# A change to a kernel

A Trainium2 kernel in Tile. Each change is traced through the code before it is run; then its result is given, and at the end why.

## The inputs

From the reference program:

~~~python
D_MODEL = 1024
BATCH = 1
SEQ = 256
DEPTH = 1
FOX_HEADS = 8
FOX_HEAD_DIM = 64
FOX_WIDTH = FOX_HEADS * FOX_HEAD_DIM
RET_HEADS = 4
RET_HEAD_DIM = 128
RET_WIDTH = RET_HEADS * RET_HEAD_DIM
MIX_WIDTH = FOX_WIDTH + RET_WIDTH
D_FF = 4 * D_MODEL
Q_BLOCK = 128
RET_CHUNK = 128
ROPE_BASE = 10000.0
EPS = 1e-6
N_MOD = 6
IN_COLS = 4 * FOX_WIDTH + FOX_HEADS + 4 * RET_WIDTH
DEPTH_2 = 2
NSA_HEADS = 8
NSA_KV_GROUPS = 2
NSA_HPG = NSA_HEADS // NSA_KV_GROUPS
NSA_HEAD_DIM = 64
NSA_WIDTH = NSA_HEADS * NSA_HEAD_DIM
NSA_KV_WIDTH = NSA_KV_GROUPS * NSA_HEAD_DIM
NSA_N_KV = 6
CMP_BLOCK = 32
CMP_STRIDE = 16
SEL_BLOCK = 64
SEL_TOP_N = 16
WINDOW = 512
NSA_QBLOCK = 64
POOL_WINDOWS = (2, 4, 8, 16)
POOL_GROUPS = len(POOL_WINDOWS)
POOL_WIDTH = D_MODEL - NSA_WIDTH
POOL_GROUP_DIM = POOL_WIDTH // POOL_GROUPS
A_IN = NSA_WIDTH + NSA_N_KV * NSA_KV_WIDTH + 3 * NSA_HEADS + POOL_WIDTH
GLA_HEADS = 4
GLA_KEY_WIDTH = D_MODEL // 2
GLA_VAL_WIDTH = D_MODEL
GLA_GATE_RANK = 16
def setup_inputs(seed=0):
    out = dict(first_inputs(seed))
    for name, value in second_inputs(seed + 1).items():
        if name != "x":
            out[name + "_2"] = value
    return out
def setup_inputs(seed=0):
    import zlib
    import numpy as np
    out = dict(_drawn_inputs(seed))
    spreads = {}
    factors = {'q_norm_gain': 8.0,
     'k_norm_gain': 8.0,
     'fox_out_gain': 8.0,
     'ret_out_gain': 7.239,
     'a_cmp_pos_2': 7.672,
     'a_cmp_b1_2': 54.69,
     'c_gate_b_2': 5.543}
    for name, (base, spread) in spreads.items():
        noise = np.random.default_rng([zlib.crc32(name.encode()), seed]).standard_normal(out[name].shape)
        drawn = base * np.exp(spread * noise) if base else spread * noise
        out[name] = __import__('jax').numpy.asarray(drawn.astype(out[name].dtype))
    for name, factor in factors.items():
        out[name] = (out[name] * factor).astype(out[name].dtype)
    return out
~~~

## The kernel

This version passes the check below. Parts that the changes do not touch are left out, as marked.

~~~python
import math
from contextlib import ExitStack
import numpy as np
import concourse.bass as bass
import concourse.tile as tile
from concourse import mybir
from concourse._compat import with_exitstack
F32 = mybir.dt.float32
F32R = mybir.dt.float32r
BF16 = mybir.dt.bfloat16
U8 = mybir.dt.uint8
AF = mybir.ActivationFunctionType
ALU = mybir.AluOpType
AX = mybir.AxisListType
PSUM = bass.MemoryType.PSUM
P = 128
D = 1024
KT = 8
ALPHA = 4 ** 0.25
EPS = 1e-6
LN_EPS = 1e-5
NEG = -1e30
UNIT = 1088
C_ID, C_TRI, C_ONE, C_BTRI, C_SUF, C_MASK, C_GLA = (128 * i for i in range(7))
C_CMPA = 896
C_CMPM = C_CMPA + 32
C_END = C_CMPM + 32
V_C = 0
V_BADA = V_C + 8
V_GMIX = V_BADA + 48
V_GQ = V_GMIX + 8
V_GK = V_GQ + 1
V_BF = V_GK + 1
V_LN = V_BF + 8
V_PSC = V_LN + 64
V_NG = V_PSC + 4
V_POS = V_NG + 8
V_B1 = V_POS + 32
V_END = V_B1 + 2
@with_exitstack
def net(ctx: ExitStack, tc: tile.TileContext, a: dict, out: bass.AP):
    nc = tc.nc
    nc.scalar.preload_act_table_set("natural_log_exp_and_others")
    one = ctx.enter_context(tc.tile_pool(name="one", bufs=1))
    wp = ctx.enter_context(tc.tile_pool(name="wp", bufs=1))
    sp = ctx.enter_context(tc.tile_pool(name="sp", bufs=1))
    ps = ctx.enter_context(tc.tile_pool(name="ps", bufs=1, space=PSUM))
    uid = [0]
    def nm(s):
        uid[0] += 1
        return f"{s}_{uid[0]}"
    def b4(dt=F32, s="b4"):
        return sp.tile([P, 1056], dt, tag="b4", bufs=10, name=nm(s))[:, :1024]
    def b2(dt=F32, s="b2"):
        return sp.tile([P, 512], dt, tag="b2", bufs=10, name=nm(s))
    def aug():
        return sp.tile([P, 1056], F32, tag="b4", bufs=10, name=nm("aug")).rearrange("p (j h n) -> p j h n", j=2, h=8)
    def sm(n, s="sm", dt=F32, p=P):
        return sp.tile([P, n], dt, tag="sm%d" % (32 if n <= 32 else 128), bufs=24 if n <= 32 else 5, name=nm(s))[:p]
    def xt(s="x"):
        return sp.tile([P, 1024], F32, tag="x", bufs=4, name=nm(s))
    def actT(s):
        return sp.tile([P, KT, 256], F32R, tag="actT", bufs=4, name=nm(s))
    def bankA(s="pa"):
        return ps.tile([P, 512], F32, tag="A", bufs=6, name=nm(s))
    def bankT(s="pt"):
        return ps.tile([P, 512], F32, tag="T", bufs=2, name=nm(s))
    V, S, G, T = nc.vector, nc.scalar, nc.gpsimd, nc.tensor
    def tt(o, x, y, op, e=None):
        (e or V).tensor_tensor(o, x, y, op=op)
    def mm(o, l, r, start, stop):
        T.matmul(o, l, r, start=start, stop=stop)
    def mm3(o, lhs, rhs, start, stop):
        (lh, ll), (rh, rl) = lhs, rhs
        mm(o, lh, rl, start, False)
        mm(o, ll, rh, False, False)
        mm(o, lh, rh, False, stop)
    cst = one.tile([P, C_END], F32, name="cst")
    vec = one.tile([P, V_END], F32, name="vec")
    xin = [xt("x0"), xt("x1")]
    nc.sync.dma_start(vec, a["vec"])
    for t in range(2):
        nc.sync.dma_start(xin[t], a["x"][t * P:(t + 1) * P, :])
    nc.sync.dma_start(cst, a["cst"])
    ident = cst[:, C_ID:C_ID + P]
    tri = cst[:, C_TRI:C_TRI + P]
    ones = cst[:, C_ONE:C_ONE + P]
    identb = one.tile([P, P], BF16, name="identb")
    maskb = one.tile([P, P], BF16, name="maskb")
    glam = one.tile([P, P], U8, name="glam")
    G.tensor_copy(identb, ident)
    G.tensor_copy(maskb, cst[:, C_MASK:C_MASK + P])
    G.tensor_copy(glam, cst[:, C_GLA:C_GLA + P])
    def load(src, n, ada=False):
        raw = wp.tile([P, 1024 if ada else UNIT], F32, tag="rada" if ada else "raw", bufs=2 if ada else 3, name=nm("raw"))
        nc.sync.dma_start(raw[:, :n], src)
        return raw[:, :n]
    def unit(src, n, e=None):
        raw = load(src, n)
        hi = wp.tile([P, UNIT], F32R, tag="wh", bufs=7, name=nm("wh"))[:, :n]
        lo = wp.tile([P, UNIT], F32R, tag="wl", bufs=7, name=nm("wl"))[:, :n]
        S.copy(hi, raw)
        tt(lo, raw, hi.bitcast(F32), ALU.subtract, e)
        return hi, lo
    def rstd(v, n):
        y = sm(n, "rs")
        w = sm(n, "rw")
        S.activation(w, v, AF.Ln)
        S.activation(y, w, AF.Exp, scale=-0.5)
        if n == 1:
            V.tensor_scalar(w, y, y, v, op0=ALU.mult, op1=ALU.mult)
        else:
            tt(w, y, y, ALU.mult)
            tt(w, w, v, ALU.mult)
        V.tensor_scalar(w, w, -0.5, 1.5, op0=ALU.mult, op1=ALU.add)
        r = sm(n, "rr")
        tt(r, y, w, ALU.mult)
        return r
    def bc(v, n):
        return v.unsqueeze(2).to_broadcast([v.shape[0], v.shape[1], n])
    def g3(x, k):
        return x.rearrange("p (k n) -> p k n", k=k)
    def transposes(src, n=4):
        pt = bankT()
        for i in range(n):
            T.transpose(pt[:, i * P:(i + 1) * P], src[:, i * P:(i + 1) * P], ident)
        return pt
    def split_T(src, t, hi, lo, g=None, b=None, k0=0, nk=8):
        for h in range(nk // 4):
            pt = g3(transposes(src[:, h * 512:(h + 1) * 512]), 4)
            ks = slice(k0 + 4 * h, k0 + 4 * h + 4)
            ho, lo_ = hi[:, ks, t * P:(t + 1) * P], lo[:, ks, t * P:(t + 1) * P]
            if g is None:
                S.copy(ho, pt)
                tt(lo_, pt, ho.bitcast(F32), ALU.subtract)
                continue
            h32 = g3(b2(s="h32"), 4)
            tt(h32, pt, bc(g[:, ks], P), ALU.mult)
            if b is not None:
                tt(h32, h32, bc(b[:, ks], P), ALU.add)
            S.copy(ho, h32)
            tt(lo_, h32, ho.bitcast(F32), ALU.subtract)
    def pair(hi, lo, k, t):
        return hi[:, k, t * P:(t + 1) * P], lo[:, k, t * P:(t + 1) * P]
    class Units:
        def __init__(self, src, idx, ncol, nk):
            self.src, self.idx, self.ncol, self.nk, self.got = src, idx, ncol, nk, {}
        def get(self, k):
            u = k // self.nk
            if u not in self.got:
                hi, lo = unit(self.src[self.idx + u, :, :self.nk * self.ncol], self.nk * self.ncol)
                self.got[u] = (g3(hi, self.nk), g3(lo, self.nk))
            hi, lo = self.got[u]
            return hi[:, k % self.nk], lo[:, k % self.nk]
    def proj_ts(h, us, t):
        acc = bankA("pj")
        for k in range(KT):
            mm3(acc[:, :us.ncol], pair(*h, k, t), us.get(k), k == 0, k == KT - 1)
        return acc
    def proj_ws(h, src, idx):
        acc = bankA("pw")
        for j in range(2):
            hi, lo = unit(src[idx + j, :, :1024], 1024)
            hi, lo = g3(hi, KT), g3(lo, KT)
            o = acc[:, j * 256:(j + 1) * 256]
            for k in range(KT):
                mm(o, hi[:, k], h[1][:, k], k == 0, False)
                mm(o, lo[:, k], h[0][:, k], False, False)
                mm(o, hi[:, k], h[0][:, k], False, k == KT - 1)
        return g3(acc, 2)
    cs = one.tile([P, 8], F32, name="cs")
    e8 = sm(8)
    S.activation(e8, vec[:, V_C:V_C + 8], AF.Exp, scale=-1.0)
    V.tensor_scalar(e8, e8, 1.0, None, op0=ALU.add)
    r8 = sm(8)
    V.reciprocal(r8, e8)
    tt(cs, vec[:, V_C:V_C + 8], r8, ALU.mult)
    modb = one.tile([P, 32], F32, name="modb")
    for i, j in enumerate((0, 1, 3, 4)):
        V.tensor_scalar(modb[:, i * 8:(i + 1) * 8], vec[:, V_BADA + j * 8:V_BADA + j * 8 + 8],
                        1.0 if j in (1, 4) else 0.0, None, op0=ALU.add)
    modc = one.tile([P, 32], F32, name="modc")
    def rms_scale(x, t):
        junk = b4(s="sq")
        ss = sm(1)
        S.activation(junk, x, AF.Square, accum_out=ss)
        v = sm(1)
        V.tensor_scalar(v, ss, 1.0 / D, EPS, op0=ALU.mult, op1=ALU.add)
        return rstd(v, 1)
    xnT = [b4(s="xnT") for _ in range(2)]
    for t in range(2):
        r = rms_scale(xin[t], t)
        xn = b4(s="xn")
        V.tensor_scalar(xn, xin[t], r, None, op0=ALU.mult)
        for h in range(2):
            pt = transposes(xn[:, h * 512:(h + 1) * 512])
            V.tensor_copy(xnT[t][:, h * 512:(h + 1) * 512], pt)
    hA = (actT("hAh"), actT("hAl"))
    ffw = one.tile([P, 64], F32, name="ffw")
    nc.sync.dma_start(ffw, a["w_ff"])
    accs = {}
    ffp = bankT("ffp")
    for kb in range(KT):
        raws = [load(a["w_ada_m"][kb, i], 1024, True) for i in range(2)]
        accA = sm(256, "ada")
        for k in range(KT):
            w = g3(raws[k // 4], 4)[:, k % 4]
            if k == 0:
                V.tensor_scalar(accA, w, cs[:, 0:1], None, op0=ALU.mult)
            else:
                V.scalar_tensor_tensor(accA, w, cs[:, k:k + 1], accA, op0=ALU.mult, op1=ALU.add)
        pm = bankT("pm")
# ... lines 213 to 215 left out
            tt(modc[:, j * 8 + kb:j * 8 + kb + 1], pm[:, j:j + 1], modb[:, j * 8 + kb:j * 8 + kb + 1], ALU.add)
        h32 = sm(256, "h32")
        for t in range(2):
            S.activation(h32[:, t * P:(t + 1) * P], xnT[t][:, kb * P:(kb + 1) * P], AF.Identity,
                         scale=modc[:, 8 + kb:9 + kb], bias=modc[:, kb:kb + 1])
        S.copy(hA[0][:, kb], h32)
        tt(hA[1][:, kb], h32, hA[0][:, kb].bitcast(F32), ALU.subtract)
        wa = unit(a["w_in_a"][kb, :, :1024], 1024, G)
        wb = unit(a["w_in_a"][kb, :, 1024:1536], 512)
        cols = [(w[0][:, c * 512:(c + 1) * 512], w[1][:, c * 512:(c + 1) * 512])
                for w, n in ((wa, 2), (wb, 1)) for c in range(n)]
        for t in range(2):
            for c in range(3):
                if kb == 0:
                    accs[t, c] = bankA("acc")
                mm3(accs[t, c], pair(*hA, kb, t), cols[c], kb == 0, kb == KT - 1)
            mm(ffp[:, t * 8:t * 8 + 8], h32[:, t * P:(t + 1) * P], ffw[:, kb * 8:kb * 8 + 8], kb == 0 and t == 0,
               kb == KT - 1 and t == 1)
    def ada_vec(i):
        acc = b4(s="ada")
        for k in range(KT):
            raw = load(a["w_ada_r"][i, k], 1024, True)
            if k == 0:
                V.tensor_scalar(acc, raw, cs[:, 0:1], None, op0=ALU.mult)
            else:
                V.scalar_tensor_tensor(acc, raw, cs[:, k:k + 1], acc, op0=ALU.mult, op1=ALU.add)
        return acc
    def gate_bc(i, j):
        acc = ada_vec(i)
        for h in range(2):
            row = b2(s="row")[0:1]
            nc.sync.dma_start(row, a["b_gate"][j:j + 1, h * 512:(h + 1) * 512])
            tt(acc[0:1, h * 512:(h + 1) * 512], acc[0:1, h * 512:(h + 1) * 512], row, ALU.add)
        g = b4(s="gate")
        for h in range(2):
            pt = bankT("pg")
            mm(pt, ones, acc[:, h * 512:(h + 1) * 512], True, True)
            S.copy(g[:, h * 512:(h + 1) * 512], pt)
        return g
    def mod_cols(i, j):
        acc = ada_vec(i)
        pt = bankT("pm")
        for k in range(KT):
            mm(pt[:, k:k + 1], acc[:, k * P:(k + 1) * P], ones[:, 0:1], True, True)
        tt(modc[:, j * 8:j * 8 + 8], pt[:, :8], modb[:, j * 8:j * 8 + 8], ALU.add)
    gq = one.tile([P, 1], F32, name="gq")
# ... lines 262 to 264 left out
    def fox_in(t):
        z = sm(8)
        tt(z, ffp[:, t * 8:t * 8 + 8], vec[:, V_BF:V_BF + 8], ALU.add)
        w = sm(8)
        S.activation(w, z, AF.Abs)
        S.activation(w, w, AF.Exp, scale=-1.0)
        S.activation(w, w, AF.Ln, bias=1.0)
        lf = one.tile([P, 8], F32, name=f"logf{t}")
        V.scalar_tensor_tensor(lf, z, 0.0, w, op0=ALU.min, op1=ALU.subtract)
        logf[t] = lf
        ss = sm(16)
        for j in range(2):
            sq = b2(s="sq")
            S.activation(sq, accs[t, j], AF.Square)
            V.tensor_reduce(ss[:, j * 8:j * 8 + 8], g3(sq, 8), axis=AX.X, op=ALU.add)
        v = sm(16)
        V.tensor_scalar(v, ss, 1.0 / 64, EPS, op0=ALU.mult, op1=ALU.add)
        r = rstd(v, 16)
        pc = bankT("cum")
        mm(pc[:, :8], tri, lf, True, t == 0)
        if t == 1:
            mm(pc[:, :8], ones, logf[0], False, True)
        res = aug()
        for j in range(2):
            x = res[:, j]
            G.memset(x[:, :, 64 + j], 1.0)
            if j == 0:
                V.tensor_copy(x[:, :, 65], pc[:, :8])
            else:
                V.tensor_scalar(x[:, :, 64], pc[:, :8], -1.0, None, op0=ALU.mult)
            tt(x[:, :, 0:64], g3(accs[t, j], 8), bc(r[:, j * 8:j * 8 + 8], 64), ALU.mult)
        fv[t] = b2(s="fv")
        S.copy(fv[t], accs[t, 2])
        for j, (d, g) in enumerate(((fqT, gq), (fkT, vec[:, V_GK:V_GK + 1]))):
            d[t] = b4(s="fT")
            for h in range(2):
                pt = bankT("fpt")
                for i in range(4):
                    T.transpose(pt[0:66, i * P:(i + 1) * P], res[:, j, 4 * h + i, :], ident)
                S.activation(d[t][0:66, h * 512:(h + 1) * 512], pt[0:66, :], AF.Identity, scale=g[0:66])
    mixed = (actT("mxh"), actT("mxl"))
    gmix = vec[:, V_GMIX:V_GMIX + 8]
    def sigmoid(src, s):
        o = b2(s=s)
        S.activation(o, src, AF.Exp, scale=-1.0)
        S.activation(o, o, AF.Ln, bias=1.0)
        S.activation(o, o, AF.Exp, scale=-1.0)
        return o
    def fox_core(t):
        nk = t + 1
        hb = 4 // nk
        rs = sm(8)
        o = bankA("fo")
        for b in range(8 // hb):
            lg = bankA("lg")
            lg4 = lg.rearrange("p (h k n) -> p h k n", h=hb, k=nk)
            for i in range(hb):
                h = b * hb + i
                for k in range(nk):
                    mm(lg4[:, i, k], fqT[t][0:66, h * P:(h + 1) * P], fkT[k][0:66, h * P:(h + 1) * P], i + k == 0, False)
            mm(lg4[:, :, t], identb, maskb[:, None, :].to_broadcast([P, hb, P]), False, True)
            nmx = sm(4)
            V.tensor_reduce(nmx[:, :hb], g3(lg, hb), axis=AX.X, op=ALU.max, negate=True)
            p = b2(s="p")
            for i in range(hb):
                h = b * hb + i
                S.activation(g3(p, hb)[:, i], g3(lg, hb)[:, i], AF.Exp, bias=nmx[:, i:i + 1],
                             accum_out=rs[:, h:h + 1])
            pt = transposes(p)
            pT = b2(s="pT")
            V.tensor_copy(pT, pt)
            for i in range(hb):
                h = b * hb + i
                for k in range(nk):
                    j = i * nk + k
                    mm(o[:, h * 64:(h + 1) * 64], pT[:, j * P:(j + 1) * P], fv[k][:, h * 64:(h + 1) * 64],
                       k == 0, k == t)
        ri = sm(8)
        V.reciprocal(ri, rs)
        sq = b2(s="sq")
        S.activation(sq, o, AF.Square)
        ss = sm(8)
        V.tensor_reduce(ss, g3(sq, 8), axis=AX.X, op=ALU.add)
        tt(ss, ss, ri, ALU.mult)
        tt(ss, ss, ri, ALU.mult)
        V.tensor_scalar(ss, ss, 1.0 / 64, EPS, op0=ALU.mult, op1=ALU.add)
        r = rstd(ss, 8)
        tt(r, r, ri, ALU.mult)
        fo = b2(s="fo")
        tt(g3(fo, 8), g3(o, 8), bc(r, 64), ALU.mult)
        return fo
    def fox_out(t, fo, fog):
        tt(fo, fo, sigmoid(fog, "sf"), ALU.mult)
        split_T(fo, t, *mixed, g=gmix, k0=0, nk=4)
    rope = b2(s="rope")
    nc.sync.dma_start(rope, a["rope"])
    dec = b4(s="dec")
    nc.sync.dma_start(dec, a["dec"])
    rT, rv = {}, {}
    def ret_rope(t, j, acc):
        cosf = rope[:, t * 256:t * 256 + P][:, None, :].to_broadcast([P, 4, P])
        sinf = rope[:, t * 256 + P:t * 256 + 2 * P]
        x = g3(acc, 4)
        o, w = b2(s="rp"), b2(s="rw")
        tt(g3(o, 4), x, cosf, ALU.mult)
        for h in range(2):
            d, s_ = slice(h * 64, h * 64 + 64), slice(64 - h * 64, 128 - h * 64)
            tt(g3(w, 4)[:, :, d], x[:, :, s_], sinf[:, d][:, None, :].to_broadcast([P, 4, 64]), ALU.mult)
        tt(o, o, w, ALU.add, G)
        pt = transposes(o)
        rT[t, j] = b2(s="rT")
        S.copy(rT[t, j], pt)
    def ret_core(t):
        sts = []
        for m in range(t + 1):
            st = bankA("st")
            for h in range(4):
                hs = slice(h * P, (h + 1) * P)
                mm(st[:, hs], rT[m, 1][:, hs], rT[t, 0][:, hs], True, True)
            sb = b2(s="st")
            tt(g3(sb, 4), g3(st, 4), g3(dec, 4)[:, :, (t - m) * P:(t - m + 1) * P], ALU.mult)
            sts.append(sb)
        o = bankA("ro")
        for h in range(4):
            hs = slice(h * P, (h + 1) * P)
            for m in range(t + 1):
                mm(o[:, hs], sts[m][:, hs], rv[m][:, hs], m == 0, m == t)
        return head_rms(o, 4, 1.0 / P, EPS)
    def head_rms(o, nh, inv, eps):
        sq = b2(s="sq")
        S.activation(sq, o, AF.Square)
        ss = sm(nh)
        V.tensor_reduce(ss, g3(sq, nh), axis=AX.X, op=ALU.add)
        V.tensor_scalar(ss, ss, inv, eps, op0=ALU.mult, op1=ALU.add)
        r = rstd(ss, nh)
        ro = b2(s="ro")
        tt(g3(ro, nh), g3(o, nh), bc(r, 512 // nh), ALU.mult)
        return ro
    def ret_out(t, ro, rg):
        s = sigmoid(rg, "sr")
        tt(s, s, rg, ALU.mult)
        tt(ro, ro, s, ALU.mult)
        split_T(ro, t, *mixed, g=gmix, k0=4, nk=4)
    for t in range(2):
        fox_in(t)
    grp = [Units(a["w_in_b"], 4 * i, 512, 2) for i in range(5)]
    fo, ro = {}, {}
    for j in range(2):
        for t in range(2):
            acc = proj_ts(hA, grp[j], t)
            ret_rope(t, j, acc)
        fo[j] = fox_core(j)
    for t in range(2):
        acc = proj_ts(hA, grp[2], t)
        rv[t] = b2(s="rv")
        S.copy(rv[t], acc)
    gm = gate_bc(0, 0)
    for t in range(2):
        ro[t] = ret_core(t)
    mod_cols(1, 2)
    mod_cols(2, 3)
    for t in range(2):
        fox_out(t, fo[t], proj_ts(hA, grp[3], t))
    for t in range(2):
        ret_out(t, ro[t], proj_ts(hA, grp[4], t))
    def out_part(src, m, ks):
        us = [unit(src[k], 1024) for k in ks]
        for t in range(2):
            acc = [bankA("wo") for _ in range(2)]
            for (hi, lo), k in zip(us, ks):
                for c in range(2):
                    cs_ = slice(c * 512, (c + 1) * 512)
                    mm3(acc[c], pair(*m, k, t), (hi[:, cs_], lo[:, cs_]), k == ks[0], k == ks[-1])
            yield t, acc
    def mlp(w1a, w1b, w2, h, done):
        NTS = 2
        LATE = 3
        uT = {}
        def relu2(src):
            r = b2(s="relu")
            S.activation(r, src, AF.Relu)
            u = b2(s="sq")
            tt(u, r, r, ALU.mult, G)
            return u
        for t in range(2):
            for p in range(NTS):
                if t == 0:
                    uT[p] = (b2(F32R, "uh"), b2(F32R, "ul"))
                    uT[p, "w"] = Units(w1a, 2 * p, 256, 4)
                acc = proj_ts(h, uT[p, "w"], t)
                r = sm(256, "ur")
                S.activation(r, acc[:, :256], AF.Relu)
                tt(r, r, r, ALU.mult, G)
                pt = g3(transposes(r, 2)[:, :256], 2)
                ho, lo = (g3(x, 2)[:, :, t * P:(t + 1) * P] for x in uT[p])
                S.copy(ho, pt)
                tt(lo, pt, ho.bitcast(F32), ALU.subtract)
        def m1(p):
            acc = proj_ws(h, w1b, 2 * (p - NTS))
            u = relu2(acc.rearrange("p a n -> p (a n)"))
            uT[p] = (b2(F32R, "uh"), b2(F32R, "ul"))
            S.copy(uT[p][0], u)
            tt(uT[p][1], u, uT[p][0].bitcast(F32), ALU.subtract)
        ws = {}
        acc = {}
        def m2(p, t):
            for j in range(2):
                f = 2 * p + j
                if f not in ws:
                    ws[f] = unit(w2[f], 1024)
                hi, lo = ws[f]
                sl = slice(j * 256 + t * P, j * 256 + (t + 1) * P)
                for c in range(2):
                    if (t, c) not in acc:
                        acc[t, c] = bankA("m2")
                    cs_ = slice(c * 512, (c + 1) * 512)
                    mm3(acc[t, c], (uT[p][0][:, sl], uT[p][1][:, sl]), (hi[:, cs_], lo[:, cs_]), f == 0, f == 31)
        for p in range(16):
            if p + 2 < 16 and p + 2 >= NTS:
                m1(p + 2)
            if p < 16 - LATE:
                for t in range(2):
                    m2(p, t)
        for t in range(2):
            for p in range(16 - LATE, 16):
                m2(p, t)
            done(t, (acc[t, 0], acc[t, 1]))
    x1 = [xt("x1a"), xt("x1b")]
    hB = (actT("hBh"), actT("hBl"))
    def add_gated(dst, x, banks, g):
        for c in range(2):
            cs_ = slice(c * 512, (c + 1) * 512)
            w = b2(s="ga")
            tt(w, banks[c], g[:, cs_], ALU.mult)
            tt(dst[:, cs_], w, x[:, cs_], ALU.add)
    for t, acc in out_part(a["w_out"], mixed, (0, 1, 2, 3)):
        add_gated(x1[t], xin[t], acc, gm)
    for t, acc in out_part(a["w_out"], mixed, (4, 5, 6, 7)):
        add_gated(x1[t], x1[t], acc, gm)
        r = rms_scale(x1[t], t)
        xn = b4(s="xn")
        V.tensor_scalar(xn, x1[t], r, None, op0=ALU.mult)
        split_T(xn, t, *hB, g=modc[:, 24:32], b=modc[:, 16:24])
    gf = gate_bc(3, 1)
    x2 = [xt("x2a"), xt("x2b")]
    hC = (actT("hCh"), actT("hCl"))
    def done1(t, banks):
        add_gated(x2[t], x1[t], banks, gf)
        split_T(x2[t], t, *hC)
    mlp(a["m1a"], a["m1b"], a["m1o"], hB, done1)
    def lnv(i):
        return vec[:, V_LN + i * 8:V_LN + i * 8 + 8]
    def ln_bc(i):
        r = []
        for j in range(2):
            x = b4(s="lnb")
            nc.sync.dma_start(x, a["ln_nat"][i + j].unsqueeze(0).to_broadcast([P, 1024]))
            r.append(x)
        return r
    def add_res(y, x, banks, alpha):
        for c in range(2):
            cs_ = slice(c * 512, (c + 1) * 512)
            V.scalar_tensor_tensor(y[:, cs_], x[:, cs_], alpha, banks[c], op0=ALU.mult, op1=ALU.add)
    def layer_norm(banks, x, alpha=ALPHA):
        y = b4(s="y")
        st = sm(12)
        add_res(y, x, banks, alpha)
        for c in range(2):
            cs_ = slice(c * 512, (c + 1) * 512)
            V.bn_stats(st[:, c * 6:c * 6 + 6], y[:, cs_])
        mv = sm(2)
        V.bn_aggr(mv, g3(st, 2))
        v = sm(1)
        V.tensor_scalar(v, mv[:, 1:2], LN_EPS, None, op0=ALU.add)
        r = rstd(v, 1)
        V.tensor_scalar(y, y, mv[:, 0:1], r, op0=ALU.subtract, op1=ALU.mult)
        return y
    def ln_step(t, banks, x, i, nat, h, x_new, alpha=ALPHA):
        z = layer_norm(banks, x, alpha)
        split_T(z, t, *h, g=lnv(i), b=lnv(i + 1))
        tt(x_new, z, nat[0], ALU.mult, G)
        tt(x_new, x_new, nat[1], ALU.add, G)
    nsu = [Units(a["a_in_ts"], 2 * i, n, 4) for i, n in ((0, 256), (1, 268), (2, 268))]
    mixB = (actT("nmh"), actT("nml"))
    vkv = [b2(s="vkv")[:, :256] for _ in range(2)]
    un = [b2(s="un") for _ in range(2)]
    gat = [one.tile([P, 24], F32, name=f"gat{t}") for t in range(2)]
    def nsa_v(t):
        S.copy(vkv[t], proj_ts(hC, nsu[0], t)[:, :256])
    def nsa_u0(t):
        acc = proj_ts(hC, nsu[1], t)
        S.activation(gat[t], acc[:, :24], AF.Exp, scale=-1.0)
        V.tensor_scalar(gat[t], gat[t], 1.0, None, op0=ALU.add)
        V.reciprocal(gat[t], gat[t])
        V.tensor_copy(un[t][:, 0:244], acc[:, 24:268])
    def nsa_u1(t):
        V.tensor_copy(un[t][:, 244:512], proj_ts(hC, nsu[2], t)[:, :268])
    for f in (nsa_v, nsa_u0, nsa_u1):
        f(0)
    cmpw = [b4(s="cw1") for _ in range(2)]
    for j in range(2):
        nc.sync.dma_start(cmpw[j], a["cmp_w1"][j])
    cw2 = one.tile([64, P], F32, name="cw2")
    nc.sync.dma_start(cw2, a["cmp_w2"])
    acc = proj_ws(hC, a["a_in_ws"], 0)
    stk = b4(s="stk").rearrange("p (k g n) -> p k g n", k=2, g=2)
    for g in range(2):
        src = acc[64 * g:64 * g + 64]
        S.copy(stk[0:64, :, g, :], src)
        V.tensor_copy(stk[64:128, :, g, 0:255], src[:, :, 1:256])
    acc = proj_ws(hC, a["a_in_ws"], 2)
    kTg = [b2(s="kTg") for _ in range(2)]
    for g in range(2):
        (S.copy if g == 0 else V.tensor_copy)(kTg[g][0:64], acc[64 * g:64 * g + 64].rearrange("p a n -> p (a n)"))
    qTn = [b4(s="qTn") for _ in range(2)]
    for b in range(2):
        acc = proj_ws(hC, a["a_in_ws"], 4 + 2 * b)
        for t in range(2):
            for par in range(2):
                src = acc[64 * par:64 * par + 64, :, t * P:(t + 1) * P]
                dst = qTn[t][0:64].rearrange("p (h n) -> p h n", h=8)[:, 4 * b + par:4 * b + par + 3:2]
                if par == 0:
                    S.activation(dst, src, AF.Identity, scale=0.125)
                else:
                    V.tensor_scalar(dst, src, 0.125, None, op0=ALU.mult)
    blk = b4(s="blk")[:, :960].rearrange("p (k l g i) -> p k l g i", k=2, l=16, g=2)
# ... lines 591 to 605 left out
    V.tensor_scalar(hw, hw, 0.044715, 1.0, op0=ALU.mult, op1=ALU.add)
    tt(hw, hw, hx, ALU.mult)
    S.activation(hw, hw, AF.Exp, scale=-2.0 * math.sqrt(2.0 / math.pi))
    V.tensor_scalar(hw, hw, 1.0, None, op0=ALU.add)
# ... lines 610 to 618 left out
    vcm = one.tile([15, P], F32, name="vcm")
    V.tensor_copy(vcm, pk[0:15, 64:192])
    def nsa_core(t):
# ... lines 622 to 631 left out
        V.tensor_reduce(mx, w3, axis=AX.X, op=ALU.max)
# ... lines 633 to 636 left out
        V.tensor_reduce(fc, w3, axis=AX.X, op=ALU.add)
# ... lines 638 to 642 left out
        for b in range(2):
            pt = bankT("pct")
            for i in range(4):
                T.transpose(pt[0:15, i * P:(i + 1) * P], w3[:, 4 * b + i, :], ident)
            S.copy(pcT[0:15, b * 512:(b + 1) * 512], pt[0:15, :])
        for g in range(2):
            o = bankA("no")
            oP = [o[64 * par:64 * par + 64, 0:256].rearrange("p (a n) -> p a n", a=2) for par in range(2)]
            for par in range(2):
                rhs = g3(pcT[0:15, g * 512:(g + 1) * 512], 4)[:, par:par + 3:2]
                mm(oP[par], vcm[:, g * 64:g * 64 + 64], rhs, True, False)
            pTs = [[b2(s="npT") for _ in range(nk)] for _ in range(2)]
            for i in range(0, 4, 2 // nk):
                hs = list(range(i, i + 2 // nk))
                lg = bankA("nl")
                lg5 = lg.rearrange("p (h b k n) -> p h b k n", h=len(hs), b=2, k=nk)
                for n, hh in enumerate(hs):
                    h = 4 * g + hh
                    rhs = g3(kTg[g][0:64], 2)[:, :, 0:nk * P]
                    mm(lg5[:, n].rearrange("p b k n -> p b (k n)"), qTn[t][0:64, h * P:(h + 1) * P], rhs, n == 0, False)
                md = lg5[:, :, :, t].rearrange("p h b n -> p (h b) n")
                mm(md, identb, maskb[:, None, :].to_broadcast([P, 2 * len(hs), P]), False, True)
                nm_ = sm(4)
                nb = 2 * len(hs)
                V.tensor_reduce(nm_[:, :nb], g3(lg, nb), axis=AX.X, op=ALU.max, negate=True)
                p = b2(s="np")
                rs = sm(4)
                for q in range(nb):
                    S.activation(g3(p, nb)[:, q], g3(lg, nb)[:, q], AF.Exp, bias=nm_[:, q:q + 1],
                                 accum_out=rs[:, q:q + 1])
                f = sm(4)
# ... lines 674 to 682 left out
                            pass
                for br in range(2):
                    for k in range(nk):
                        dst = g3(pTs[br][k], 4)[:, i:i + len(hs)]
                        (S.copy if (br + k) % 2 else V.tensor_copy)(dst, pt[:, :, br, k])
            for br in range(2):
                for k in range(nk):
                    for par in range(2):
                        rhs = g3(pTs[br][k], 4)[:, par:par + 3:2]
                        mm(oP[par], vkv[k][:, br * P + g * 64:br * P + g * 64 + 64], rhs, False, br == 1 and k == t)
            ho, lo = (m[:, 2 * g:2 * g + 2, t * P:(t + 1) * P] for m in mixB)
            src = g3(o[:, 0:256], 2)
            S.copy(ho, src)
            tt(lo, src, ho.bitcast(F32), ALU.subtract)
    for f in (nsa_v, nsa_u0, nsa_u1):
        f(1)
    for t in range(2):
        nsa_core(t)
    poA, poB = b4(s="poA"), b2(s="poB")
    nc.sync.dma_start(poA, a["poolc"][:, 0:1024])
    nc.sync.dma_start(poB, a["poolc"][:, 1024:1536])
    pw = b2(s="pw")
    nc.sync.dma_start(pw, a["pool_w"])
    for g in range(4):
        gs = slice(g * P, (g + 1) * P)
        pr = bankA("pr")
        mm(pr[:, 0:P], un[0][:, gs], poA[:, g * 256:g * 256 + P], True, True)
        mm(pr[:, P:256], un[0][:, gs], poA[:, g * 256 + P:g * 256 + 256], True, False)
        mm(pr[:, P:256], un[1][:, gs], poB[:, gs], False, True)
        rT_ = sm(256, "prT")
        V.tensor_copy(rT_, pr[:, :256])
        py = bankA("py")
        mm(py[:, :256], pw[:, gs], rT_, True, True)
        sc_ = vec[:, V_PSC + g:V_PSC + g + 1]
        S.activation(mixB[0][:, 4 + g], py[:, :256], AF.Identity, scale=sc_)
        V.scalar_tensor_tensor(mixB[1][:, 4 + g], py[:, :256], sc_, mixB[0][:, 4 + g].bitcast(F32),
                               op0=ALU.mult, op1=ALU.subtract)
    x3 = [xt("x3a"), xt("x3b")]
    hD = (actT("hDh"), actT("hDl"))
    for t, acc in out_part(a["a_out"], mixB, (4, 5, 6, 7)):
        add_res(x3[t], x2[t], acc, ALPHA)
    nat = ln_bc(0)
    for t, acc in out_part(a["a_out"], mixB, (0, 1, 2, 3)):
        ln_step(t, acc, x3[t], 0, nat, hD, x3[t], 1.0)
    x4 = [xt("x4a"), xt("x4b")]
    hE = (actT("hEh"), actT("hEl"))
    nat2 = ln_bc(2)
    mlp(a["m2a"], a["m2b"], a["m2o"], hD, lambda t, b: ln_step(t, b, x3[t], 2, nat2, hE, x4[t]))
    gw2 = b2(s="gw2")
    nc.sync.dma_start(gw2[0:17], a["gla_w2"])
    mixC = (actT("gmh"), actT("gml"))
    gv_u = [Units(a["c_in_v0"], 0, 272, 4), Units(a["c_in_v1"], 0, 512, 2), Units(a["c_in_v2"], 0, 256, 4)]
    vt = [b4(s="vt") for _ in range(2)]
    loga, E, Ei, kuE, bl = {}, {}, {}, {}, {}
    def gla_a(t):
        acc = proj_ts(hE, gv_u[0], t)
        av = sm(16)
        V.tensor_copy(av, acc[:, 0:16])
        S.copy(vt[t][:, 0:256], acc[:, 16:272])
        pt = bankT("pa")
        T.transpose(pt[0:16, 0:P], av, ident)
        aT = sm(P, "aT", p=17)
        G.memset(aT, 1.0)
        V.tensor_copy(aT[0:16], pt[0:16, 0:P])
        z = bankA("gz")
        mm(z, aT, gw2[0:17], True, True)
        w = b2(s="gw")
# ... lines 750 to 752 left out
        V.scalar_tensor_tensor(w, z, 0.0, w, op0=ALU.min, op1=ALU.subtract)
        loga[t] = w
        pb = bankA("gb")
        for h in range(4):
            hs = slice(h * P, (h + 1) * P)
# ... lines 758 to 767 left out
    def gla_v(t, i):
        c0, n = ((256, 512), (768, 256))[i - 1]
        acc = proj_ts(hE, gv_u[i], t)
        (S.copy if i == 1 else V.tensor_copy)(vt[t][:, c0:c0 + n], acc[:, :n])
    gla_a(0)
    gla_v(0, 1)
# ... lines 774 to 781 left out
    for b in range(2):
        acc = proj_ws(hE, a["c_in_k"], 2 * b)
        for t in range(2):
            src = acc[:, :, t * P:(t + 1) * P]
# ... lines 786 to 788 left out
        S.copy(g3(kT0, 4)[:, 2 * b:2 * b + 2], acc[:, :, 0:P])
    sf = bankA("sf")
    mm(sf, cst[:, C_SUF:C_SUF + P], loga[0], True, True)
    sfe = b2(s="sfe")
# ... lines 793 to 796 left out
    for b in range(2):
        pst = bankA("pst")
        for i in range(2):
            h = 2 * b + i
            mm(pst[:, i * 256:(i + 1) * 256], ks[:, h * P:(h + 1) * P], vt[0][:, h * 256:(h + 1) * 256], True, True)
        S.copy(state[:, b * 512:(b + 1) * 512], pst)
    for b in range(2):
        acc = proj_ws(hE, a["c_in_q"], 2 * b)
        for t in range(2):
            hs = slice(2 * b, 2 * b + 2)
            V.scalar_tensor_tensor(g3(qtT[t], 4)[:, hs], acc[:, :, t * P:(t + 1) * P], P ** -0.5, g3(E[t], 4)[:, hs],
                                   op0=ALU.mult, op1=ALU.mult)
    go = {}
    def gla_core(t):
        pa = bankA("att")
        po = bankT("off")
        for h in range(4):
            hs = slice(h * P, (h + 1) * P)
            mm(pa[:, hs], ktT[t][:, hs], qtT[t][:, hs], True, True)
            mm(po[0:64, h * 64:h * 64 + 64], kuT[t][:, h * 64:h * 64 + 64], qtT[t][:, h * P + 64:(h + 1) * P],
               True, True)
        at = b2(s="at")
        G.memset(at, 0.0)
        V.copy_predicated(g3(at, 4), glam[:, None, :].to_broadcast([P, 4, P]), g3(pa, 4))
        S.copy(g3(at[0:64], 4)[:, :, 64:128], g3(po[0:64, 0:256], 4))
        if t == 1:
            qx = b2(s="qx")
            G.tensor_copy(g3(qx, 4)[:, :, 0:64], g3(qtT[1], 4)[:, :, 0:64])
            tt(g3(qx, 4)[:, :, 64:128], g3(qtT[1], 4)[:, :, 64:128],
               g3(E[1], 4)[:, :, 63:64].to_broadcast([P, 4, 64]), ALU.mult)
        res = []
        for b in range(2):
            o = bankA("go")
            for i in range(2):
                h = 2 * b + i
                os_ = slice(i * 256, (i + 1) * 256)
                mm(o[:, os_], at[:, h * P:(h + 1) * P], vt[t][:, h * 256:(h + 1) * 256], True, t == 0)
                if t == 1:
                    mm(o[:, os_], qx[:, h * P:(h + 1) * P], state[:, h * 256:(h + 1) * 256], False, True)
            res.append(head_rms(o, 2, 1.0 / 256, LN_EPS))
        return res
    for t in range(2):
        go[t] = gla_core(t)
    ru = [Units(a["c_in_r"], 4 * i, 512, 2) for i in range(2)]
    for b in range(2):
        for t in range(2):
            acc = proj_ts(hE, ru[b], t)
            s = sigmoid(acc, "gs")
            tt(s, s, acc, ALU.mult)
            tt(s, s, go[t][b], ALU.mult)
            split_T(s, t, *mixC, g=vec[:, V_NG:V_NG + 8], k0=4 * b, nk=4)
    x5 = [xt("x5a"), xt("x5b")]
    hF = (actT("hFh"), actT("hFl"))
    for t, acc in out_part(a["c_out"], mixC, (0, 1, 2, 3)):
        add_res(x5[t], x4[t], acc, ALPHA)
    nat = ln_bc(4)
    for t, acc in out_part(a["c_out"], mixC, (4, 5, 6, 7)):
        ln_step(t, acc, x5[t], 4, nat, hF, x5[t], 1.0)
    natF = ln_bc(6)
    def final(t, banks):
        z = layer_norm(banks, x5[t])
        for c in range(2):
            cs_ = slice(c * 512, (c + 1) * 512)
            tt(z[:, cs_], z[:, cs_], natF[0][:, cs_], ALU.mult)
            tt(z[:, cs_], z[:, cs_], natF[1][:, cs_], ALU.add)
            nc.sync.dma_start(out[t * P:(t + 1) * P, cs_], z[:, cs_])
    mlp(a["m3a"], a["m3b"], a["m3o"], hF, final)
def _constants():
    f = np.float32
    j = np.arange(P)
    c = np.zeros((P, C_END), f)
    c[:, C_ID:C_ID + P] = np.eye(P)
    c[:, C_TRI:C_TRI + P] = j[:, None] <= j[None, :]
    c[:, C_ONE:C_ONE + P] = 1.0
    same = (j[:, None] // 64) == (j[None, :] // 64)
# ... lines 872 to 883 left out
    rope = np.concatenate([cos, cos, -sin, sin], 1).reshape(2, P, 256).transpose(1, 0, 2).reshape(P, 512)
    lg = np.log(1.0 - 2.0 ** (-5.0 - np.arange(4)))
    diff = (np.arange(256)[None, :] - j[:, None]).astype(np.float64)
    dec = np.where(diff[:, None, :] >= 0, np.exp(np.maximum(diff, 0)[:, None, :] * lg[None, :, None]), 0.0) * P ** -0.5
    A = np.zeros((4, 256, 256))
    for g, w in enumerate((2, 4, 8, 16)):
# ... lines 890 to 892 left out
    AT = A.transpose(2, 0, 1)
    pool = np.concatenate([AT[:P].reshape(P, 1024), AT[P:, :, P:].reshape(P, 512)], 1)
    return c, rope.astype(f), dec.reshape(P, 1024).astype(f), pool.astype(f)
def _arrays(i):
    f = np.float32
    A = np.ascontiguousarray
    i = {k: np.asarray(v) for k, v in i.items()}
    c, rope, dec, pool = _constants()
    def cols(v, n):
        return v.reshape(n, P).T
    def ts(w, nk):
        n = w.shape[1]
        return w.reshape(KT // nk, nk, P, n).transpose(0, 2, 1, 3).reshape(KT // nk, P, nk * n)
    def ws(w):
        n = w.shape[1] // P
        return w.reshape(KT, P, n, P).transpose(2, 1, 0, 3).reshape(n, P, 1024)
    def pad(us):
        m = max(u.shape[2] for u in us)
        return np.concatenate([np.pad(u, ((0, 0), (0, 0), (0, m - u.shape[2]))) for u in us], 0)
    v = np.zeros((P, V_END), f)
    v[:, V_C:V_C + 8] = cols(i["c"][0], 8)
# ... lines 914 to 924 left out
    v[:, V_NG:V_NG + 8] = np.tile(cols(i["c_norm_g_2"][0], 2), (1, 4))
# ... lines 926 to 968 left out
def kernel(**inputs):
# ... lines 970 to 973 left out
    for name, x in _arrays(inputs).items():
        arrays[f"in_{name}_dram"] = x
        aps[name] = nc.dram_tensor(f"in_{name}_dram", x.shape, F32, kind="ExternalInput").ap()
    out = nc.dram_tensor("out_0_dram", (256, D), F32, kind="ExternalOutput").ap()
    with tile.TileContext(nc) as tc:
        net(tc, aps, out)
    r = _run(nc, [arrays], core_ids=[0])
    return r.results[0]["out_0_dram"].reshape(1, 256, D)
~~~

## The check

Each version is built for the chip and then run in the instruction-level simulator with its race detector on. The run must end, and the outputs must be finite and agree with the reference within bounds. A version can fail by a data race, a semaphore race, a deadlock, NaN or inf, wrong values, a read of memory that it has not written, or a refusal by the build. The simulator fills memory that was never written with NaN and refuses most reads of bytes that still belong to an earlier tile. Tile gives a tile its slot at its first write; tiles of one tag take their slots in the order in which the code first writes them, while other ready work may be reordered; a deadlock over slots is found when the kernel is built.

## Change 1, to the kernel above

~~~diff
--- before.py
+++ after.py
@@ -52,17 +52,19 @@
     def b4(dt=F32, s="b4"):
         return sp.tile([P, 1056], dt, tag="b4", bufs=10, name=nm(s))[:, :1024]
     def b2(dt=F32, s="b2"):
-        return sp.tile([P, 512], dt, tag="b2", bufs=10, name=nm(s))
+        return sp.tile([P, 512], dt, tag="b2", bufs=14, name=nm(s))
     def aug():
         return sp.tile([P, 1056], F32, tag="b4", bufs=10, name=nm("aug")).rearrange("p (j h n) -> p j h n", j=2, h=8)
     def sm(n, s="sm", dt=F32, p=P):
         return sp.tile([P, n], dt, tag="sm%d" % (32 if n <= 32 else 128), bufs=24 if n <= 32 else 5, name=nm(s))[:p]
     def xt(s="x"):
-        return sp.tile([P, 1024], F32, tag="x", bufs=4, name=nm(s))
+        return sp.tile([P, 1024], F32, tag="x", bufs=2, name=nm(s))
     def actT(s):
         return sp.tile([P, KT, 256], F32R, tag="actT", bufs=4, name=nm(s))
     def bankA(s="pa"):
-        return ps.tile([P, 512], F32, tag="A", bufs=6, name=nm(s))
+        return ps.tile([P, 512], F32, tag="A", bufs=4, name=nm(s))
+    def bankL(s="pl"):
+        return ps.tile([P, 512], F32, tag="L", bufs=2, name=nm(s))
     def bankT(s="pt"):
         return ps.tile([P, 512], F32, tag="T", bufs=2, name=nm(s))
     V, S, G, T = nc.vector, nc.scalar, nc.gpsimd, nc.tensor
@@ -77,10 +79,10 @@
         mm(o, lh, rh, False, stop)
     cst = one.tile([P, C_END], F32, name="cst")
     vec = one.tile([P, V_END], F32, name="vec")
-    xin = [xt("x0"), xt("x1")]
+    xs = [xt("x0"), xt("x1")]
     nc.sync.dma_start(vec, a["vec"])
     for t in range(2):
-        nc.sync.dma_start(xin[t], a["x"][t * P:(t + 1) * P, :])
+        nc.sync.dma_start(xs[t], a["x"][t * P:(t + 1) * P, :])
     nc.sync.dma_start(cst, a["cst"])
     ident = cst[:, C_ID:C_ID + P]
     tri = cst[:, C_TRI:C_TRI + P]
@@ -152,13 +154,13 @@
                 self.got[u] = (g3(hi, self.nk), g3(lo, self.nk))
             hi, lo = self.got[u]
             return hi[:, k % self.nk], lo[:, k % self.nk]
-    def proj_ts(h, us, t):
-        acc = bankA("pj")
+    def proj_ts(h, us, t, bank=bankA):
+        acc = bank("pj")
         for k in range(KT):
             mm3(acc[:, :us.ncol], pair(*h, k, t), us.get(k), k == 0, k == KT - 1)
         return acc
-    def proj_ws(h, src, idx):
-        acc = bankA("pw")
+    def proj_ws(h, src, idx, bank=bankA):
+        acc = bank("pw")
         for j in range(2):
             hi, lo = unit(src[idx + j, :, :1024], 1024)
             hi, lo = g3(hi, KT), g3(lo, KT)
@@ -189,9 +191,9 @@
         return rstd(v, 1)
     xnT = [b4(s="xnT") for _ in range(2)]
     for t in range(2):
-        r = rms_scale(xin[t], t)
+        r = rms_scale(xs[t], t)
         xn = b4(s="xn")
-        V.tensor_scalar(xn, xin[t], r, None, op0=ALU.mult)
+        V.tensor_scalar(xn, xs[t], r, None, op0=ALU.mult)
         for h in range(2):
             pt = transposes(xn[:, h * 512:(h + 1) * 512])
             V.tensor_copy(xnT[t][:, h * 512:(h + 1) * 512], pt)
@@ -227,7 +229,7 @@
         for t in range(2):
             for c in range(3):
                 if kb == 0:
-                    accs[t, c] = bankA("acc")
+                    accs[t, c] = bankA("acc") if c < 2 else bankL("acc")
                 mm3(accs[t, c], pair(*hA, kb, t), cols[c], kb == 0, kb == KT - 1)
             mm(ffp[:, t * 8:t * 8 + 8], h32[:, t * P:(t + 1) * P], ffw[:, kb * 8:kb * 8 + 8], kb == 0 and t == 0,
                kb == KT - 1 and t == 1)
@@ -316,7 +318,7 @@
         rs = sm(8)
         o = bankA("fo")
         for b in range(8 // hb):
-            lg = bankA("lg")
+            lg = bankL("lg")
             lg4 = lg.rearrange("p (h k n) -> p h k n", h=hb, k=nk)
             for i in range(hb):
                 h = b * hb + i
@@ -377,7 +379,7 @@
     def ret_core(t):
         sts = []
         for m in range(t + 1):
-            st = bankA("st")
+            st = bankL("st")
             for h in range(4):
                 hs = slice(h * P, (h + 1) * P)
                 mm(st[:, hs], rT[m, 1][:, hs], rT[t, 0][:, hs], True, True)
@@ -409,11 +411,11 @@
         fox_in(t)
     grp = [Units(a["w_in_b"], 4 * i, 512, 2) for i in range(5)]
     fo, ro = {}, {}
+    for t in range(2):
+        fo[t] = fox_core(t)
     for j in range(2):
         for t in range(2):
-            acc = proj_ts(hA, grp[j], t)
-            ret_rope(t, j, acc)
-        fo[j] = fox_core(j)
+            ret_rope(t, j, proj_ts(hA, grp[j], t))
     for t in range(2):
         acc = proj_ts(hA, grp[2], t)
         rv[t] = b2(s="rv")
@@ -451,7 +453,7 @@
                 if t == 0:
                     uT[p] = (b2(F32R, "uh"), b2(F32R, "ul"))
                     uT[p, "w"] = Units(w1a, 2 * p, 256, 4)
-                acc = proj_ts(h, uT[p, "w"], t)
+                acc = proj_ts(h, uT[p, "w"], t, bankL)
                 r = sm(256, "ur")
                 S.activation(r, acc[:, :256], AF.Relu)
                 tt(r, r, r, ALU.mult, G)
@@ -460,7 +462,7 @@
                 S.copy(ho, pt)
                 tt(lo, pt, ho.bitcast(F32), ALU.subtract)
         def m1(p):
-            acc = proj_ws(h, w1b, 2 * (p - NTS))
+            acc = proj_ws(h, w1b, 2 * (p - NTS), bankL)
             u = relu2(acc.rearrange("p a n -> p (a n)"))
             uT[p] = (b2(F32R, "uh"), b2(F32R, "ul"))
             S.copy(uT[p][0], u)
@@ -489,7 +491,6 @@
             for p in range(16 - LATE, 16):
                 m2(p, t)
             done(t, (acc[t, 0], acc[t, 1]))
-    x1 = [xt("x1a"), xt("x1b")]
     hB = (actT("hBh"), actT("hBl"))
     def add_gated(dst, x, banks, g):
         for c in range(2):
@@ -498,19 +499,18 @@
             tt(w, banks[c], g[:, cs_], ALU.mult)
             tt(dst[:, cs_], w, x[:, cs_], ALU.add)
     for t, acc in out_part(a["w_out"], mixed, (0, 1, 2, 3)):
-        add_gated(x1[t], xin[t], acc, gm)
+        add_gated(xs[t], xs[t], acc, gm)
     for t, acc in out_part(a["w_out"], mixed, (4, 5, 6, 7)):
-        add_gated(x1[t], x1[t], acc, gm)
-        r = rms_scale(x1[t], t)
+        add_gated(xs[t], xs[t], acc, gm)
+        r = rms_scale(xs[t], t)
         xn = b4(s="xn")
-        V.tensor_scalar(xn, x1[t], r, None, op0=ALU.mult)
+        V.tensor_scalar(xn, xs[t], r, None, op0=ALU.mult)
         split_T(xn, t, *hB, g=modc[:, 24:32], b=modc[:, 16:24])
     gf = gate_bc(3, 1)
-    x2 = [xt("x2a"), xt("x2b")]
     hC = (actT("hCh"), actT("hCl"))
     def done1(t, banks):
-        add_gated(x2[t], x1[t], banks, gf)
-        split_T(x2[t], t, *hC)
+        add_gated(xs[t], xs[t], banks, gf)
+        split_T(xs[t], t, *hC)
     mlp(a["m1a"], a["m1b"], a["m1o"], hB, done1)
     def lnv(i):
         return vec[:, V_LN + i * 8:V_LN + i * 8 + 8]
@@ -559,8 +559,9 @@
         V.tensor_copy(un[t][:, 0:244], acc[:, 24:268])
     def nsa_u1(t):
         V.tensor_copy(un[t][:, 244:512], proj_ts(hC, nsu[2], t)[:, :268])
-    for f in (nsa_v, nsa_u0, nsa_u1):
-        f(0)
+    for t in range(2):
+        nsa_v(t)
+        nsa_u0(t)
     cmpw = [b4(s="cw1") for _ in range(2)]
     for j in range(2):
         nc.sync.dma_start(cmpw[j], a["cmp_w1"][j])
@@ -654,7 +655,7 @@
             pTs = [[b2(s="npT") for _ in range(nk)] for _ in range(2)]
             for i in range(0, 4, 2 // nk):
                 hs = list(range(i, i + 2 // nk))
-                lg = bankA("nl")
+                lg = bankL("nl")
                 lg5 = lg.rearrange("p (h b k n) -> p h b k n", h=len(hs), b=2, k=nk)
                 for n, hh in enumerate(hs):
                     h = 4 * g + hh
@@ -694,10 +695,10 @@
             src = g3(o[:, 0:256], 2)
             S.copy(ho, src)
             tt(lo, src, ho.bitcast(F32), ALU.subtract)
-    for f in (nsa_v, nsa_u0, nsa_u1):
-        f(1)
     for t in range(2):
         nsa_core(t)
+    for t in range(2):
+        nsa_u1(t)
     poA, poB = b4(s="poA"), b2(s="poB")
     nc.sync.dma_start(poA, a["poolc"][:, 0:1024])
     nc.sync.dma_start(poB, a["poolc"][:, 1024:1536])
@@ -717,17 +718,15 @@
         S.activation(mixB[0][:, 4 + g], py[:, :256], AF.Identity, scale=sc_)
         V.scalar_tensor_tensor(mixB[1][:, 4 + g], py[:, :256], sc_, mixB[0][:, 4 + g].bitcast(F32),
                                op0=ALU.mult, op1=ALU.subtract)
-    x3 = [xt("x3a"), xt("x3b")]
     hD = (actT("hDh"), actT("hDl"))
     for t, acc in out_part(a["a_out"], mixB, (4, 5, 6, 7)):
-        add_res(x3[t], x2[t], acc, ALPHA)
+        add_res(xs[t], xs[t], acc, ALPHA)
     nat = ln_bc(0)
     for t, acc in out_part(a["a_out"], mixB, (0, 1, 2, 3)):
-        ln_step(t, acc, x3[t], 0, nat, hD, x3[t], 1.0)
-    x4 = [xt("x4a"), xt("x4b")]
+        ln_step(t, acc, xs[t], 0, nat, hD, xs[t], 1.0)
     hE = (actT("hEh"), actT("hEl"))
     nat2 = ln_bc(2)
-    mlp(a["m2a"], a["m2b"], a["m2o"], hD, lambda t, b: ln_step(t, b, x3[t], 2, nat2, hE, x4[t]))
+    mlp(a["m2a"], a["m2b"], a["m2o"], hD, lambda t, b: ln_step(t, b, xs[t], 2, nat2, hE, xs[t]))
     gw2 = b2(s="gw2")
     nc.sync.dma_start(gw2[0:17], a["gla_w2"])
     mixC = (actT("gmh"), actT("gml"))
@@ -808,7 +807,7 @@
                                    op0=ALU.mult, op1=ALU.mult)
     go = {}
     def gla_core(t):
-        pa = bankA("att")
+        pa = bankL("att")
         po = bankT("off")
         for h in range(4):
             hs = slice(h * P, (h + 1) * P)
@@ -845,16 +844,15 @@
             tt(s, s, acc, ALU.mult)
             tt(s, s, go[t][b], ALU.mult)
             split_T(s, t, *mixC, g=vec[:, V_NG:V_NG + 8], k0=4 * b, nk=4)
-    x5 = [xt("x5a"), xt("x5b")]
     hF = (actT("hFh"), actT("hFl"))
     for t, acc in out_part(a["c_out"], mixC, (0, 1, 2, 3)):
-        add_res(x5[t], x4[t], acc, ALPHA)
+        add_res(xs[t], xs[t], acc, ALPHA)
     nat = ln_bc(4)
     for t, acc in out_part(a["c_out"], mixC, (4, 5, 6, 7)):
-        ln_step(t, acc, x5[t], 4, nat, hF, x5[t], 1.0)
+        ln_step(t, acc, xs[t], 4, nat, hF, xs[t], 1.0)
     natF = ln_bc(6)
     def final(t, banks):
-        z = layer_norm(banks, x5[t])
+        z = layer_norm(banks, xs[t])
         for c in range(2):
             cs_ = slice(c * 512, (c + 1) * 512)
             tt(z[:, cs_], z[:, cs_], natF[0][:, cs_], ALU.mult)
~~~

### Trace

1. The hunks in order:
   - Tag `b2` grows from 10 to 14 slots of 2048 bytes. Tag `x` shrinks from 4 to 2 slots of 4096 bytes. PSUM tag `A` shrinks from 6 to 4, and new tag `L` has 2.
   - `xin` becomes `xs`, renamed in the DMA and the first norm.
   - `proj_ts` and `proj_ws` take a `bank` argument.
   - `accs[t, 2]` moves to `L`, as do `lg` in `fox_core` and `st` in `ret_core`.
   - Both `fox_core` calls now precede the `grp[0]` and `grp[1]` projections.
   - The projections inside `mlp` use `L`.
   - x1 to x5 all become `xs`, updated in place.
   - `nsa_v` and `nsa_u0` run for both t before the compression part. `nsa_u1` runs after `nsa_core`.
   - `nl` and `att` move to `L`.

2. Space. SBUF per partition gains 4 * 2048 = 8192 bytes on `b2` and loses 2 * 4096 = 8192 on `x`, a net of zero. PSUM has 4 + 2 + 2 = 8 tiles of 512 fp32, 2 KiB each. The Trainium skill's PSUM page gives 8 banks per partition, so all 8 are used and none is missing.

3. First projection. At kb = 0, t = 0 takes A, A, L and t = 1 takes A, A, L. That makes four A banks and two L banks, all held to kb = 7. Does anything in the loop need a seventh? `ffp` holds one T bank and `pm` uses the other. `fox_in(t)` reads `accs[t, 0]` and `accs[t, 1]` for Square and the product, and copies `accs[t, 2]` into `fv[t]`. Its `cum` bank is read before the `fpt` transposes, so one T bank rotates beside `ffp`. After `fox_in(1)` all six accumulators are free. This closes.

4. Fox moved forward. Which inputs does `fox_core` read? `fqT[t]`, `fkT[k]` for k up to t, and `fv[k]` are all written by the two `fox_in` calls; `identb` and `maskb` are older. Nothing comes from `ret_rope`. For t = 0: nk 1, hb 4, two `lg` trips on L, one `o` on A. For t = 1: nk 2, hb 2, four `lg` trips through two L slots. Each `lg` is released after its Exp reads, which need only a `p` tile. `o` stays on A and does not compete. No cycle.

5. `b2` residents there. `rope` is first written before `fox_in`. With `fv` 2, `fo` up to 2, and `p`, `pT`, `sq` transient, the count is about 8. Then `fv` is dead; `rope`, `fo` 2 and `rT` 4 make 7, plus `o` and `w` make 9. At `ret_core`, `fo` 2, `rT` 4 and `rv` 2 make 8; for t = 1, two `sb` make 10, then `sq`, and `ro` joins `ro[0]`, for at most 13 even without early release. There are 14 slots. Closed.

6. `ret_core(1)`: two `st` banks on L, each read by its multiply into `sb`, and `o` on A. The last user of L before the two `ret_core` calls was `fox_core(1)`, already finished in code order. `proj_ts` before it uses A one bank at a time, and `gate_bc` and `mod_cols` use T.

7. Weight slots. `grp[j]` has nk = 2, so four hi/lo pairs out of 7 live over both t; the next group's fifth to seventh pairs fit, and its fourth waits for a release by the last trip of `grp[j]`, which needs nothing later. No cycle.

8. `mlp` banks. `m2` holds `acc[t, c]`, exactly 4 A banks from p = 0 to p = 15. Does anything else in the loop ask for A? The t/p loop calls `proj_ts(h, ..., t, bankL)` and `m1` calls `proj_ws(..., bankL)`, while `transposes` uses T. `done(0, ...)` calls `add_gated` and `split_T`, or `ln_step`, or `final`; none takes A. Middle trip p = 7: `m1(9)` takes L, relu frees it, and `m2(7, t)` continues the groups. Last: p = 13 to 15 for t = 0, done, then t = 1. Each m2 bank holds one group with start at f = 0 and stop at f = 31. `out_part` before it uses two A banks per t; four can be live and are freed by `add_gated` or `add_res`. Closed; one missed `bankA` in `m1` would have deadlocked.

9. `b2` in `mlp`: three `uT` pairs (6), `r` and `u` (2), then `ga` and `h32` in the tail. Below 14.

10. In-place `xs`. Is an old value needed after overwriting? `add_gated(xs[t], xs[t], ...)` reads `x[:, cs_]` and writes the same columns elementwise in one instruction, each half once. x is next read by `rms_scale` and the scale into `xn`; `hB` is a separate copy. `done1` adds again to x1, then `split_T(xs[t])` reads the new value, as x2 did. `add_res(xs, xs, acc, ALPHA)` reads x2, giving x3. `ln_step` first builds `y` from x and banks, then GpSimd writes `x_new`; the second op reads `x_new` and `nat[1]`. In the second mlp x3 is read only by that `add_res`, with alpha ALPHA, before x4 replaces it. x5 and `final` follow the same way. Tile orders the GpSimd overwrite behind the Vector read of one tile. `xs[0]` and `xs[1]` are distinct slots, both written by DMA at the start, so tag `x` never asks for a third slot. No printed line keeps a use of `xin`, x1, x2, x3, x4 or x5 as these tiles.

11. NSA order. `nsa_v(0)`, `nsa_u0(0)`, `nsa_v(1)`, `nsa_u0(1)` hold `nsu[0]` and `nsu[1]`, two unit pairs each: 4 of 7, released before `proj_ws`. `nsu[2]` loads only at `nsa_u1(0)`. Does something read `un[:, 244:512]` earlier? Its printed reader is the pool loop, g = 1 covering columns 128 to 255 first touching 244, and it follows both `nsa_u1` calls. `gat[t]` and `vkv[t]` are ready before `nsa_core`.

12. `hC` lives longer. Tag `actT` has 4: `hC` 2 and `mixB` 2, the latter first written in `nsa_core` on the slots `hB` left after mlp 1. `nsa_u1` reads `hC` and needs no new actT slot. `hD` is first written after it, in the slots of `hC`. No cycle.

13. `nsa_core` banks: `o` on A, `nl` on L, transposes on T. For t = 1 there are four `nl` trips per g with nk 2, each freed by its Exps. `b2` there: `vkv` 2, `un` 2, `kTg` 2, `pTs` 4 make 10, plus `np` 11. Parts of `nsa_core` and lines 591 to 605 and 610 to 618 are left out, so their A use cannot be counted; the printed residents leave three A banks free beside `o`.

14. GLA: `pa` on L, `off` on T, `go` on A, read by `head_rms` each. In `gla_a`, `acc`, `z` and `gb` are three A tiles at most in the printed lines. The left-out lines of `gla_a` are not guessed at.

15. Operands: L tiles have the same shape, dtype and space as A tiles, so engine access rules are unchanged. On bank sharing, the Trainium skill's PSUM page warns that a second start in an open bank × quadrant clears bits; each bank still holds the same groups in the same order as its tile, and no two tiles share a bank.

16. Weighing: no fault follows from the printed lines. The riskiest access is `m2` holding all four A banks through the loop, closed by `proj_ws(h, w1b, 2 * (p - NTS), bankL)`. The next is the in-place `xs`, closed by `layer_norm` consuming x before `tt(x_new, ...)`. The remaining risk is a left-out line holding many A banks. The forecast is a pass.

Verdict before the run: it passes the check (chance of passing: 90 in 100).

### Result

The version passed the check.

## Why change 1 passed

A near version deadlocked:

~~~text
DeadlockException: Deadlock detected!
Tile nl_869_4343 (needed by I-4344, InstMatmult from kernel.py::74) is waiting for a slot of tag 'L' of pool 'ps' (bufs=2); all of that tag's slots are held by nl_857_4299, nl_863_4321.
Tile np_859_4304 (needed by I-4306, InstActivation from kernel.py::674) is waiting for a slot of tag 'b2' of pool 'sp' (bufs=10); all of that tag's slots are held by kTg_777_3892, kTg_778_3893, npT_847_4273, npT_848_4274, npT_849_4275, npT_850_4276, un_742_3621, un_743_3622, vkv_740_3619, vkv_741_3620.
[cut]
~~~

From that version to this one (the hunks that bear on the fault; 6 others are left out):

~~~diff
--- before.py
+++ after.py
@@ -53,5 +53,5 @@
         return sp.tile([P, 1056], dt, tag="b4", bufs=10, name=nm(s))[:, :1024]
     def b2(dt=F32, s="b2"):
-        return sp.tile([P, 512], dt, tag="b2", bufs=10, name=nm(s))
+        return sp.tile([P, 512], dt, tag="b2", bufs=14, name=nm(s))
     def aug():
         return sp.tile([P, 1056], F32, tag="b4", bufs=10, name=nm("aug")).rearrange("p (j h n) -> p j h n", j=2, h=8)
@@ -59,5 +59,5 @@
         return sp.tile([P, n], dt, tag="sm%d" % (32 if n <= 32 else 128), bufs=24 if n <= 32 else 5, name=nm(s))[:p]
     def xt(s="x"):
-        return sp.tile([P, 1024], F32, tag="x", bufs=4, name=nm(s))
+        return sp.tile([P, 1024], F32, tag="x", bufs=2, name=nm(s))
     def actT(s):
         return sp.tile([P, KT, 256], F32R, tag="actT", bufs=4, name=nm(s))
~~~

The tight place is `nsa_core` at t = 1, g = 0. Two `vkv`, two `un`, two `kTg` and four `npT` tiles hold ten `b2` slots, and the second trip's `p = b2(s="np")` needs an eleventh. `bufs=14` supplies it.

With `bufs=10`, a slot can come only from `kTg[0]`, which t = 1 reads last in g = 0. Its last reads are the matmuls into the fourth `nl` bank of that g. The message closes the cycle. `nl_869` waits for an `L` slot behind `nl_857` and `nl_863`. The second trip's Exps must read `nl_857`, but their output `np_859` waits for `b2`. `kTg_777` is still on the holders' list.

The starting kernel also had ten `b2` slots. It was likely protected by `bankA` with six slots: `o` and all four `nl` tiles fit, so the matmuls could run ahead and free `kTg[0]`. Both split versions give `nl` only two `L` banks.

The four new slots cost 8192 bytes per partition. `x` going from 4 to 2 returns 8192, and the in-place `xs` makes two slots enough.

The deciding rule is that a slot is freed only after its tile's last access. It comes from the stated Tile behaviour and the message.

On a chip. No chip run of this version is shown, and a pass in the simulator leaves that open.

The trace in hindsight. The forecast was right. Step 13 decided it: its count of 10 residents plus `np` as 11 matches the message's ten holders and one waiter, and 11 fits in 14. It did not say that two `L` banks keep `kTg[0]` alive, so that ten slots would deadlock. Step 16 ranked `m2` and in-place `xs` as riskiest and left this place out. Recounted: space net 0, PSUM 8 banks, `ret_core` peak 13, `mlp` 8. Steps 13 and 14 rested partly on left-out lines; the pass settles those bank doubts for the build, as well as the in-place `xs` question for the simulator. Step 8's deadlock from a missed `bankA` is not run.

To carry over. When a change cuts the PSUM banks available to a loop, recount the SBUF tag as well: a tile that was freed by matmuls running ahead may now stay held until the loop's later trips, so the tag needs a slot for each resident plus the new tile.
